# A change to a kernel

A Trainium2 kernel in Tile. Each change is traced through the code before it is run; then its result is given, and at the end why.

## The inputs

From the reference program:

~~~python
D_MODEL = 1024
BATCH = 1
SEQ = 1024
DEPTH = 2
DEC_BATCH = 1
DEC_SEQ = 512
PAST_LEN = 128
GRID_W = 64
BLOCK = 128
EPS = 1e-6
ROPE_THETA = 10000.0
A_HEADS = 8
A_KV_HEADS = 2
A_HEAD_DIM = 64
A_GROUP = A_HEADS // A_KV_HEADS
A_WIDTH = A_HEADS * A_HEAD_DIM
A_KV_WIDTH = A_KV_HEADS * A_HEAD_DIM
B_HEADS = 4
B_KEY_DIM = 64
B_VAL_DIM = 128
RET_CHUNK = 128
B_QK_WIDTH = B_HEADS * B_KEY_DIM
B_V_WIDTH = B_HEADS * B_VAL_DIM
C_HEADS = 16
C_KV_HEADS = 2
C_HEAD_DIM = 64
C_GROUP = C_HEADS // C_KV_HEADS
C_WIDTH = C_HEADS * C_HEAD_DIM
C_KV_WIDTH = C_KV_HEADS * C_HEAD_DIM
WINDOW = 128
REL_BUCKETS = 32
REL_MAX_DIST = 128
AB_SPLITS = [A_WIDTH, A_KV_WIDTH, A_KV_WIDTH, A_WIDTH, B_QK_WIDTH, B_QK_WIDTH, B_V_WIDTH, B_V_WIDTH]
AB_IN = sum(AB_SPLITS)
AB_OUT = A_WIDTH + B_V_WIDTH
C_IN = 2 * C_WIDTH + 2 * C_KV_WIDTH
C_OUT = C_WIDTH
N_EVEN = (DEPTH + 1) // 2
N_ODD = DEPTH // 2
kernel_name = 'hybrid_axial_retention_window_encoder'
F32 = jnp.float32
def setup_inputs(seed: int = 0) -> dict:
    key = jax.random.key(seed)
    ks = jax.random.split(key, 12)
    nrm = jax.random.normal
    base_decay = np.log(-np.log(1.0 - 2.0 ** (-5.0 - np.arange(B_HEADS)))).astype(np.float32)
    return {
        'x_prompt': nrm(ks[0], (BATCH, SEQ, D_MODEL), F32),
        'x_sample': nrm(ks[1], (DEC_BATCH, DEC_SEQ, D_MODEL), F32),
        'norm_g': 1.0 + 0.02 * nrm(ks[2], (DEPTH, D_MODEL), F32),
        'w_in_ab': nrm(ks[3], (N_EVEN, D_MODEL, AB_IN), F32) * (D_MODEL ** -0.5),
        'qk_norm_a': 1.0 + 0.02 * nrm(ks[4], (N_EVEN, 2, A_HEAD_DIM), F32),
        'ret_decay': jnp.asarray(base_decay) + 0.05 * nrm(ks[5], (N_EVEN, 2, B_HEADS), F32),
        'w_out_ab': nrm(ks[6], (N_EVEN, AB_OUT, D_MODEL), F32) * (AB_OUT ** -0.5),
        'w_in_c': nrm(ks[7], (N_ODD, D_MODEL, C_IN), F32) * (D_MODEL ** -0.5),
        'sink_c': 0.5 * nrm(ks[8], (N_ODD, C_HEADS), F32),
        'w_out_c': nrm(ks[9], (N_ODD, C_OUT, D_MODEL), F32) * (C_OUT ** -0.5),
        'rel_bias': 0.5 * nrm(ks[10], (REL_BUCKETS, C_HEADS), F32),
        'final_norm': 1.0 + 0.02 * nrm(ks[11], (D_MODEL,), F32),
    }
def setup_inputs(seed=0):
    import zlib
    import numpy as np
    out = dict(_drawn_inputs(seed))
    spreads = {}
    factors = {'norm_g': 3.317, 'qk_norm_a': 8.0, 'sink_c': 64.0, 'final_norm': 8.002}
    for name, (base, spread) in spreads.items():
        noise = np.random.default_rng([zlib.crc32(name.encode()), seed]).standard_normal(out[name].shape)
        drawn = base * np.exp(spread * noise) if base else spread * noise
        out[name] = __import__('jax').numpy.asarray(drawn.astype(out[name].dtype))
    for name, factor in factors.items():
        out[name] = (out[name] * factor).astype(out[name].dtype)
    return out
~~~

## The kernel

This version passes the check below. Parts that the changes do not touch are left out, as marked.

~~~python
import numpy as np
import concourse.bass as bass
import concourse.tile as tile
from concourse import mybir
from concourse.masks import make_identity
from concourse._compat import with_exitstack
F32 = mybir.dt.float32
F32R = mybir.dt.float32r
AF = mybir.ActivationFunctionType
ALU = mybir.AluOpType
AX = mybir.AxisListType
PSUM = bass.MemoryType.PSUM
DRAM = bass.MemoryType.DRAM
P = 128
D = 1024
KT = D // P
NB = 12
SEQS = ((0, 8), (8, 12))
NG = 3
GB = 4
CW = 256
ORDER = (2, 0, 1)
BLOCKS = tuple(t * GB + j for t in ORDER for j in range(GB))
PAIRS = tuple(b // 2 for b in BLOCKS[::2])
EPS = 1e-6
PRE_A = 23
POST_A = 2
LAG_B = 4
RATE_C, RATE_T = 3.40, 3.40
NEG = -1e30
@with_exitstack
def trunk_kernel(ctx, tc, x, xT, wab, woab, wc, woc, gT, qkg, ret, sink, relb, fng,
                 ropeA, ropeB, dist, kdist, qdist, onehot, wmask, out_p0, out_p1, out_s):
    nc = tc.nc
    dma = nc.sync.dma_start
    const = ctx.enter_context(tc.tile_pool(name="const", bufs=1))
    xp = ctx.enter_context(tc.tile_pool(name="xp", bufs=1))
    wp = ctx.enter_context(tc.tile_pool(name="wp", bufs=1))
    st = ctx.enter_context(tc.tile_pool(name="st", bufs=1))
    wk = ctx.enter_context(tc.tile_pool(name="wk", bufs=1))
    pp = ctx.enter_context(tc.tile_pool(name="pp", bufs=1, space=PSUM))
    dr = ctx.enter_context(tc.tile_pool(name="dr", bufs=1, space=DRAM))
    BUFS = dict(E=12, S4=3, S2=3, H=4, Q=8, T=2, O=2)
    SIZE = dict(E=512, S4=1024, S2=512, H=512, Q=512, T=512, O=512)
    def buf(tag, name, n=None, dt=F32):
        t = wk.tile([P, SIZE[tag]], dt, tag=tag, name=name, bufs=BUFS[tag])
        return t if n is None else t[:, :n]
    def ps_s(name):
        return pp.tile([P, 512], F32, tag="s", name=name, bufs=5)
    def ps_t(name):
        return pp.tile([P, 512], F32, tag="s", name=name, bufs=5)
    ring = dict(all=[0, 1, 2], fill=[0, 1, 2], out=[0, 1, 2], i=0)
    def ps_p(name, use="fill"):
        free = ring[use]
        ring["i"] = next(i % 3 for i in range(ring["i"] + 1, ring["i"] + 4) if i % 3 in free)
        return pp.tile([P, 512], F32, tag=f"pj{ring['i']}", name=name, bufs=1)
    def ps_any(name):
        return ps_p(name, "all")
    def small(name, n, bufs=2):
        return st.tile([P, n], F32, tag=name, name=name, bufs=bufs)
    order = mybir.DependencyInfo(mybir.DependencyClass.NoSync, mybir.DependencyReason.DATA)
    pace = dict(after=None, marks=[], lag=5)
    def mark(i):
        pace["marks"].append(i.ins.name)
    def paced(fn):
        m = pace["marks"]
        pace["after"] = m[-1 - pace["lag"]] if len(m) > pace["lag"] else None
        fn()
        pace["after"] = None
    def mm(ps, lhsT, rhs, start, stop):
        i = nc.tensor.matmul(ps, lhsT=lhsT, rhs=rhs, start=start, stop=stop)
        if pace["after"] is not None:
            tc.add_manual_dep(i.ins, pace["after"], order, reason="a filler keeps to its place in the pipeline")
            pace["after"] = None
        return i
    def bcast(ap, n):
        return bass.AP(ap.tensor, ap.offset, [[0, P], [1, n]])
    def rstd_of(ss, n, width, r=None):
        ms = small("ms", 8, 3)[:, :width]
        nc.vector.tensor_scalar(ms, ss, 1.0 / n, EPS, ALU.mult, ALU.add)
        if r is None:
            r = small("rstd", 8, 4)[:, :width]
        nc.gpsimd.tensor_tensor(r, ms, nhalf[:, :width], ALU.pow)
        return r
    def scale_pool(o, i, s):
        nc.gpsimd.tensor_scalar(o, i, s, 1.0, ALU.mult, ALU.mult)
    def split(hi, lo, src, scale, pool=False):
        if scale is None:
            nc.scalar.activation(hi, src, AF.Copy)
            nc.vector.tensor_tensor(lo, src, hi.bitcast(F32), ALU.subtract)
        else:
            if pool:
                scale_pool(hi, src, scale)
            else:
                nc.scalar.activation(hi, src, AF.Copy, scale=scale)
            nc.vector.scalar_tensor_tensor(lo, src, scale, hi.bitcast(F32), ALU.mult, ALU.subtract)
    X = {}
    def new_x(k, t):
        for s in "hl":
            X[s, k, t] = xp.tile([P, 512], F32R, tag=f"x{s}{k}{t}", name=f"x{s}{k}{t}")
    def split_x(src, k, t, scale, pool=False):
        new_x(k, t)
        split(X["h", k, t], X["l", k, t], src, scale, pool)
    def load_w(arr, c, tag, lo=None, hook=None, ks=range(KT), raws=None):
        ts = {}
        for i in (k // 2 for k in ks[::2]):
            if raws is None:
                raw = wp.tile([P, 2 * CW], F32, tag="wraw", name="wraw", bufs=2)
                dma(out=raw, in_=arr[c, :, 2 * i:2 * i + 2, :].rearrange("p k n -> p (k n)"))
            else:
                raw = raws[i]
            w = wp.tile([P, 2, 2 * CW], F32R, tag=tag, name=tag, bufs=4)
            nc.gpsimd.tensor_scalar(w[:, 0, :], raw, 1.0, 1.0, ALU.mult, ALU.mult)
            (lo or nc.gpsimd).tensor_tensor(w[:, 1, :], raw, w[:, 0, :].bitcast(F32), ALU.subtract)
            ts[i] = w
            if hook is not None:
                hook(i)
        def get(s, k, a=0, n=CW):
            o = (k % 2) * CW + a
            return ts[k // 2][:, s, o:o + n]
        return get
    def proj_tm_k(ps, w, b, k, ks=range(KT)):
        t, o = b // GB, (b % GB) * P
        xh, xl = X["h", k, t][:, o:o + P], X["l", k, t][:, o:o + P]
        mm(ps, xh, w(0, k), k == ks[0], False)
        mm(ps, xh, w(1, k), False, False)
        mm(ps, xl, w(0, k), False, k == ks[-1])
    def proj_tm(ps, w, b, ks=range(KT)):
        for k in ks:
            proj_tm_k(ps, w, b, k, ks)
    def proj_pair(w, b, name):
        ps = ps_any(name)
        for j in range(2):
            proj_tm(ps[:, j * CW:(j + 1) * CW], w, b + j)
        return ps
    def proj_fm_k(ps, w, a, t, k, ks=range(KT)):
        mm(ps, w(0, k, a, P), X["h", k, t], k == ks[0], False)
        mm(ps, w(0, k, a, P), X["l", k, t], False, False)
        mm(ps, w(1, k, a, P), X["h", k, t], False, k == ks[-1])
    def transpose(o, i):
        return nc.tensor.transpose(o, i, ident)
    def sumsq(src, acc):
        junk = buf("O", "junk", src.shape[-1])
        nc.scalar.activation(junk, src, AF.Square, accum_out=acc)
    def block_rstd(parts, r=None):
        ss = small("ss", 4, 4)[:, :len(parts)]
        for i, p in enumerate(parts):
            sumsq(p, ss[:, i:i + 1])
        tot = small("ssum", 1, 4)
        nc.vector.tensor_reduce(tot, ss, AX.X, ALU.add)
        return rstd_of(tot, D, 1, r)
    def to_x(blocks, t, layer):
        for k in range(KT):
            ps = ps_t("trx")
            for j in range(GB):
                transpose(ps[:, j * P:(j + 1) * P], blocks[j][k // 4][:, (k % 4) * P:(k % 4 + 1) * P])
            split_x(ps, k, t, g_sb[:, layer * KT + k:layer * KT + k + 1])
    def load_block(src, name, tag="E"):
        hs = []
        for i in range(2):
            h = buf(tag, f"{name}{i}")
            dma(out=h, in_=src[:, i * 512:(i + 1) * 512])
            hs.append(h)
        return hs
    stored, gated, owed = {}, set(), []
    def settle():
        while owed:
            owed.pop(0)()
    def gate_pieces(w, j, k, t, gd, od, scale):
        ps = ps_p("psg")
        for kk in range(KT):
            proj_fm_k(ps, w, j * P, t, kk)
            if kk == 3:
                settle()
            if kk < KT - 1:
                yield
        with tc.high_priority():
            if scale is None:
                th = z = buf("T", "th")
                src = ps
            else:
                src = z = buf("T", "gz")
                nc.vector.tensor_tensor(z, ps, scale(t), ALU.mult)
                th = buf("T", "th")
            nc.scalar.activation(th, src, AF.Tanh, scale=0.5)
            if scale is None:
                nc.vector.scalar_tensor_tensor(z, th, 1.0, src, ALU.add, ALU.mult)
            else:
                nc.gpsimd.tensor_scalar(th, th, 1.0, 1.0, ALU.add, ALU.mult)
                nc.gpsimd.tensor_tensor(z, th, z, ALU.mult)
        if stored.get((id(od), k, t)) == GB:
            o = buf("T" if scale is None else "Q", "go")
            dma(out=o, in_=od[k][t])
            gated.add((id(gd), k, t))
            def product():
                nc.gpsimd.tensor_tensor(z, z, o, ALU.mult)
                dma(out=gd[k][t], in_=z)
            owed.append(product)
        else:
            dma(out=gd[k][t], in_=z)
        yield
    def gate_stream(warr, c0, gd, od, chunks, scale=None):
        for c in chunks:
            w = load_w(warr, c0 + c, "wg")
            for t in ORDER:
                for j in range(2):
                    yield from gate_pieces(w, j, 2 * c + j, t, gd, od, scale)
        settle()
    class Fill:
        def __init__(self, gen, rate):
            self.gens, self.rate, self.acc = [gen], rate, 0.0
        def step(self):
            self.acc += self.rate
            while self.acc >= 1.0:
                self.acc -= 1.0
                paced(self.one)
        def one(self):
            while self.gens:
                try:
                    return next(self.gens[0])
                except StopIteration:
                    self.gens.pop(0)
        def rest(self):
            while self.gens:
                self.one()
    def stage(name):
        s = wp.tile([P, 2, 2 * CW], F32R, tag="wg", name=name, bufs=4)
        return s[:, 0, :].bitcast(F32), s[:, 1, :].bitcast(F32)
    def mix_fm(t, ks, od, gd):
        for k in ks:
            o, g = stage("mo")
            if (id(gd), k, t) in gated:
                dma(out=o, in_=gd[k][t])
            else:
                dma(out=o, in_=od[k][t])
                dma(out=g, in_=gd[k][t])
                nc.gpsimd.tensor_tensor(o, o, g, ALU.mult)
            split_x(o, k, t, 0.5)
            yield
    def out_proj_fm(t, warr, ks, res, dst, finish, prev, lo, keep=False):
        acc = buf("T", "acc")
        ys = []
        for c in range(4):
            w = load_w(warr, c, "w", lo, None, ks)
            for a in range(2):
                k = 2 * c + a
                y, sq = (buf("Q", "y"), stage("sq")[0]) if keep else stage("y")
                dma(out=y, in_=res(k))
                ys.append(y)
                ps = ps_p("pso")
                for kk in ks:
                    proj_fm_k(ps, w, a * P, t, kk, ks)
                    if kk != ks[-1]:
                        yield
                for side in ahead[:1] + (prev or []):
                    next(side, None)
                nc.vector.tensor_tensor(y, ps, y, ALU.add)
                if not keep:
                    dma(out=dst[k][t], in_=y)
                nc.scalar.activation(sq if k else acc, y, AF.Square)
                if k:
                    nc.gpsimd.tensor_tensor(acc, acc, sq, ALU.add)
                yield
        dg, one = stage("dg")
        nc.gpsimd.memset(one[:, :P], 1.0)
        ps = ps_s("ssq")
        for j in range(GB):
            mm(ps[:, j:j + 1], acc[:, j * P:(j + 1) * P], one[:, 0:1], True, True)
        r = rstd_of(ps[:, :GB], D, GB)
        ps = ps_s("R")
        for j in range(GB):
            nc.vector.tensor_scalar(dg[:, j * P:(j + 1) * P], ident, r[:, j:j + 1], None, ALU.mult)
            mm(ps[:, j * P:(j + 1) * P], one[:, :P], dg[:, j * P:(j + 1) * P], True, True)
        rb = buf("T", "rb")
        nc.scalar.activation(rb, ps, AF.Copy)
        yield
        def fin():
            for k in range(KT):
                y = ys[k]
                if not keep:
                    y = stage("yn")[0] if prev is None else buf("Q", "yn")
                    dma(out=y, in_=dst[k][t])
                finish(t, k, y, rb)
                yield
        if prev is None:
            late.append(fin())
        else:
            yield from fin()
    late, ahead = [], []
    def drain(gens):
        while gens:
            for _ in gens.pop():
                pass
    def out_proj(t, warr, ks, res, finish):
        def fetch(c):
            raws = {}
            for i in (k // 2 for k in ks[::2]):
                raws[i] = buf("E", "wraw")
                dma(out=raws[i], in_=warr[c, :, 2 * i:2 * i + 2, :].rearrange("p k n -> p (k n)"))
            return raws
        def convert(c, raws):
            return load_w(warr, c, "wg" if c % 2 else "w", nc.vector, None, ks, raws)
# ... lines 303 to 306 left out
        for c in range(4):
            w = ws[c]
            if c < 3:
                with tc.high_priority():
                    ws.append(convert(c + 1, raws))
                    raws = fetch(c + 2) if c < 2 else None
            for j in range(GB):
                ps = ps_any("pso")[:, :CW]
                proj_tm(ps, w, t * GB + j, ks)
                sl = x1[j][c // 2][:, (c % 2) * CW:(c % 2 + 1) * CW]
                with tc.high_priority():
                    nc.vector.tensor_tensor(sl, ps, sl, ALU.add)
        finish(t, x1)
    def scratch(name):
        return [[dr.tile([P, 512], F32, name=f"{name}{k}{t}")[:] for t in range(NG)] for k in range(KT)]
    o_ab, g_ab, o_c, g_c = scratch("oab"), scratch("gab"), scratch("oc"), scratch("gc")
    x1_d = {b: dr.tile([P, D], F32, name=f"x1d{b}")[:] for b in range(GB, 2 * GB)}
    x1T_d, x2T_d = scratch("x1T"), scratch("x2T")
    q_d = [[dr.tile([P, CW], F32, name=f"qd{g}_{b}")[:] for b in range(NB)] for g in range(2)]
    tabq_d = dr.tile([P, 1024], F32, name="tabqd")[:].rearrange("p (f b d) -> p f b d", f=2, b=8)
    brow_d = dr.tile([16, 512], F32, name="browd")[:]
    btab_d = dr.tile([16, P, 512], F32, name="btabd")[:]
    sp_d = {(n, g, i): dr.tile([P, 1024 if i == 0 else 512], F32, name=f"sp{n}{g}{i}")[:]
            for n in ("ak", "av", "ch", "cl", "cv") for g in range(2) for i in range(2)}
    ident = const.tile([P, P], F32, name="ident")
    make_identity(nc, ident)
    nhalf = const.tile([P, 8], F32, name="nhalf")
    nc.vector.memset(nhalf, -0.5)
    g_sb = const.tile([P, 3 * KT], F32, name="g_sb")
    lg = const.tile([P, 8], F32, name="lg")
    kdec = const.tile([P, 8], F32, name="kdec")
    cdec = const.tile([P, 8], F32, name="cdec")
    sink_s = const.tile([P, 16], F32, name="sink_s")
    rs = const.tile([P, NB], F32, name="rs")
    nc.vector.memset(rs, 0.0)
    def fetch_xt(t, k):
        xt = buf("Q", "xt")
        dma(out=xt, in_=xT[k][:, t * 512:(t + 1) * 512])
        return xt
    def load_xt(t, k, xt=None):
        split_x(fetch_xt(t, k) if xt is None else xt, k, t, g_sb[:, k:k + 1], t == 2)
    def block_stats(t):
        for b in range(t * GB, t * GB + GB):
            block_rstd(load_block(x[b], "xb", "H"), rs[:, b:b + 1])
# ... lines 351 to 353 left out
    for i in range(KT // 2):
        raws.append(buf("E", "wraw"))
        dma(out=raws[i], in_=wab[4, :, 2 * i:2 * i + 2, :].rearrange("p k n -> p (k n)"))
        xts += [fetch_xt(0, 2 * i), fetch_xt(0, 2 * i + 1)]
# ... lines 358 to 362 left out
    def rope_table(i):
        tab = buf("S4", "tab").rearrange("p (f b d) -> p f b d", f=2, b=8)
        dma(out=tab, in_=ropeA)
        qk = buf("E", "qkg_s", 128)
        dma(out=qk, in_=bcast(qkg[i:i + 1], 128))
        if i == 0:
            nc.vector.tensor_scalar(qk, qk, 0.125, None, ALU.mult)
        for f in range(2):
            nc.vector.tensor_tensor(tab[:, f], tab[:, f], qk[:, f * 64:f * 64 + 64].unsqueeze(1)
                                    .to_broadcast([P, 8, 64]), ALU.mult)
        return tab
    def rope_norm(z, tb, nh, pos, tab):
# ... lines 375 to 381 left out
        for f in range(2):
            nc.gpsimd.tensor_tensor(
                tb[:, :, :, f * 32:f * 32 + 32], z[:, :, :, (1 - f) * 32:(2 - f) * 32],
                sinb[:, :, f * 32:f * 32 + 32].unsqueeze(2).to_broadcast([P, 2, nh, 32]), ALU.mult)
        nc.vector.tensor_tensor(z, z, cosb.unsqueeze(2).to_broadcast([P, 2, nh, 64]), ALU.mult)
        nc.vector.tensor_tensor(z, z, tb, ALU.add)
    def seq_tiles(dt, *names):
        return [[buf("S4", n + "0", None, dt), buf("S2", n + "1", None, dt)] for n in names]
    def at(pair, b):
        return pair[0][:, b * P:(b + 1) * P] if b < 8 else pair[1][:, (b - 8) * P:(b - 7) * P]
    def group(pair, t):
        return pair[0][:, t * 512:(t + 1) * 512] if t < 2 else pair[1]
    def spill(pair, name):
        for i in range(2):
            dma(out=sp_d[name, 1, i], in_=pair[i].bitcast(F32))
    def unspill(pair, name, i):
        nc.gpsimd.dma_start(out=pair[i], in_=sp_d[name, 1, i])
    kv_raw = []
    for t in range(NG):
        pss = [(ps_any if t == 1 and j < 3 else ps_s)("pskv")[:, :CW] for j in range(GB)]
        for k in range(KT):
            for j in range(GB):
                proj_tm_k(pss[j], wkv, t * GB + j, k)
        for j in range(0, GB, 2):
            z = buf("E", "zkv")
            for i in range(2):
                nc.scalar.activation(z[:, i * CW:(i + 1) * CW], pss[j + i], AF.Copy)
            kv_raw.append(z.rearrange("p (b s h d) -> p b s h d", b=2, s=2, h=2))
        block_stats(t)
    dma(out=tabq_d, in_=rope_table(0))
# ... lines 412 to 431 left out
    def q_late(p):
        z, tb = buf("E", "zq"), buf("H", "tbq")
        for j in range(2):
            dma(out=z[:, j * CW:(j + 1) * CW], in_=q_d[0][2 * p + j])
        tab = buf("Q", "tabs", 256).rearrange("p (f b d) -> p f b d", f=2, b=2)
        pos = (2 * p) % 8
        dma(out=tab, in_=tabq_d[:, :, pos:pos + 2, :])
        rope_norm(z.rearrange("p (b h d) -> p b h d", b=2, h=4), tb, 4, 0, tab)
        for j in range(2):
            dma(out=q_d[0][2 * p + j], in_=z[:, j * CW:(j + 1) * CW])
    def kv_pair(p):
        z = kv_raw[p]
        for j in range(2):
            nc.scalar.activation(z[:, j], z[:, j], AF.Copy, scale=rs[:, 2 * p + j:2 * p + j + 1])
        k = z[:, :, 0]
        rope_norm(k, buf("H", "tbk", 256), 2, (2 * p) % 8, rk)
    def kv_group(t):
# ... lines 449 to 454 left out
        for i in range(2):
            r0, r1 = 64 * i, 64 - 64 * i
            split(ks[i][r0:r0 + 64], ks[i][r1:r1 + 64], pt[r0:r0 + 64], None)
            for p in range(2):
                v = kv_raw[t * 2 + p][:, :, 1, i, :]
                vb = vs[i][:, p * CW:(p + 1) * CW].rearrange("p (b s d) -> p b s d", b=2, s=2)
                nc.scalar.activation(vb[:, :, 0], v, AF.Copy)
                nc.vector.tensor_tensor(vb[:, :, 1], v, vb[:, :, 0].bitcast(F32), ALU.subtract)
            for n, v in (("ak", ks[i]), ("av", vs[i])):
                dma(out=group((sp_d[n, i, 0], sp_d[n, i, 1]), t), in_=v.bitcast(F32))
    dma(out=lg, in_=bcast(ret, 8))
# ... lines 466 to 468 left out
    dma(out=kd_s, in_=kdist)
    nc.vector.tensor_tensor(kdec, kd_s, lg, ALU.mult)
    nc.scalar.activation(kdec, kdec, AF.Exp)
    nc.scalar.activation(cdec, lg, AF.Exp, scale=float(P))
    dma(out=sink_s, in_=bcast(sink, 16))
    dist_s = buf("T", "dist_s", 256).rearrange("p (a i) -> p a i", a=2)
    dma(out=dist_s, in_=dist)
    qd_s = buf("T", "qd_s", 256).rearrange("p (a i) -> p a i", a=2)
    dma(out=qd_s, in_=qdist)
# ... lines 478 to 483 left out
    for p in range(NB // 2):
        for _ in range(8):
            next(q0)
        kv_pair(p)
        if p % 2:
            kv_group(p // 2)
    ropeb = buf("S4", "ropeb").rearrange("p (f b d) -> p f b d", f=2, b=8)
    dma(out=ropeb, in_=ropeB)
    qdec = buf("S4", "qdec").rearrange("p (h a i) -> p h a i", h=4, a=2)
    for h in range(4):
        for i in range(2):
            nc.scalar.activation(qdec[:, h, i], qd_s[:, i], AF.Exp, scale=lg[:, 4 * i + h:4 * i + h + 1])
    def v4(t):
        return t.rearrange("p (b i) -> p b i", b=GB)
    def b_proj(w, b0):
        zs = []
        for j in range(0, GB, 2):
            ps = proj_pair(w, b0 + j, "psb")
            z = buf("E", "z")
            for i in range(2):
                nc.scalar.activation(z[:, i * CW:(i + 1) * CW], ps[:, i * CW:(i + 1) * CW], AF.Copy,
                                     scale=rs[:, b0 + j + i:b0 + j + i + 1])
            zs.append(z.rearrange("p (b d) -> p b d", b=2))
        return zs
    bmarks = []
    def retention(h, w, b0, b1):
        n = b1 - b0
        stt = buf("S4" if n == 8 else "S2", "stt").rearrange("p (b e) -> p b e", e=P)
        nc.gpsimd.memset(stt[0:64, 0, :], 0.0)
        nc.gpsimd.memset(stt[64:128, n - 1, :], 0.0)
        kvs = [ps_s("kv").rearrange("p (b e) -> p b e", e=P) for _ in range(n // GB)]
        parts = list(range(0, n, GB))
        tiles = []
        for i0 in parts:
# ... lines 518 to 520 left out
            for j in range(0, GB, 2):
                z = zs[j // 2]
                cosb, sinb = (ropeb[:, f, i0 + j:i0 + j + 2, :] for f in range(2))
                for i in range(2):
                    zi = z[:, :, i * 64:(i + 1) * 64]
                    nc.vector.tensor_tensor(ta[:, j:j + 2, i * 64:i * 64 + 64], zi, cosb, ALU.mult)
                    for f in range(2):
                        nc.gpsimd.tensor_tensor(
                            tb[:, j:j + 2, i * 64 + f * 32:i * 64 + f * 32 + 32], zi[:, :, (1 - f) * 32:(2 - f) * 32],
                            sinb[:, :, f * 32:f * 32 + 32], ALU.mult)
# ... lines 531 to 540 left out
            qT, kT = v4(buf("H", "qT")), v4(buf("H", "kT"))
            nc.gpsimd.memset(kT[64:128], 0.0)
            nc.scalar.activation(qT, pt, AF.Copy)
            nc.scalar.activation(kT[0:64], pt[64:128], AF.Copy)
# ... lines 545 to 549 left out
            for j in range(GB):
                mm(kvs[i0 // GB][:, j, :], kfb[:, j, :], vs[j], True, True)
                i = mm(pss[:, j, :], kT[:, j, :], qT[:, j, :], True, True)
            bmarks.append(i.ins.name)
            sT = v4(buf("E", "sT"))
            nc.vector.scalar_tensor_tensor(sT, pss, 0.125, mrel[:, h].unsqueeze(1).to_broadcast([P, GB, P]),
                                           ALU.mult, ALU.mult)
            tiles.append((vs, qfb, sT))
        return lambda: retain(h, b0, n, parts, tiles, stt, kvs)
    def retain(h, b0, n, parts, tiles, stt, kvs):
# ... lines 560 to 565 left out
        for i0, (vs, qfb, sT) in zip(parts, tiles):
# ... lines 567 to 579 left out
            for j in range(GB):
                transpose(v4(pt)[:, j, :], on[:, j, :])
            oT = buf("H", "oT")
            nc.scalar.activation(oT, pt, AF.Copy)
            dma(out=o_ab[4 + h][(b0 + i0) // GB], in_=oT)
            stored[id(o_ab), 4 + h, (b0 + i0) // GB] = GB
    def bias_table():
        oh = buf("H", "oh")
        dma(out=oh[:32], in_=onehot)
        rb = buf("H", "rb", 16)
        dma(out=rb[:32], in_=relb)
        wm = buf("H", "wm")
        dma(out=wm[:16], in_=wmask)
        pb = ps_s("pb")
        mm(pb[:16], rb[:32], oh[:32], True, True)
        nc.vector.tensor_tensor(wm[:16], pb[:16], wm[:16], ALU.add)
        dma(out=brow_d, in_=wm[:16])
        dma(out=btab_d, in_=bass.AP(brow_d.tensor, brow_d.offset, [[512, 16], [0, P], [1, 512]]))
    tail = lambda: None
    for h in range(4):
        w = ws[h]
        if h < 3:
            ws.append(load_w(wab, h + 1, "w" if h % 2 else "wg"))
        for (b0, b1) in SEQS:
            tail, last = retention(h, w, b0, b1), tail
            last()
            if 1 <= 2 * h + (b0 > 0) <= NB // 2:
                q_late(PAIRS[2 * h + (b0 > 0) - 1])
    class Back:
        def __init__(self, eget, n, vget, od, k0, t, j, gd):
            self.n, self.eget, self.vget, self.od, self.k0, self.t, self.j = n, eget, vget, od, k0, t, j
            self.e, self.gd = {}, gd
            self.po = None
        def T(self, kb):
            pt = ps_t("pte")
            for h in range(4):
                i = transpose(pt[:, h * P:(h + 1) * P], self.eget(h, kb))
            mark(i)
            self.e[kb] = eh, el = buf("H", "eh", None, F32R), buf("H", "el", None, F32R)
            split(eh, el, pt, None)
        def PV(self, kb):
            if kb == 0:
                self.po = ps_p("po", "out")
            po = self.po
            eh, el = self.e[kb]
            mm(po, self.vget(kb), eh, kb == 0, False)
            mm(po, self.vget(kb), el, False, kb == self.n - 1)
            if kb < self.n - 1:
                return
            with tc.high_priority():
                self.evac(po)
        def evac(self, po):
            lo = buf("O", "olo")[:64].rearrange("p (h q) -> p h q", h=4)
            nc.scalar.activation(lo, po[64:128].rearrange("p (h q) -> p h q", h=4), AF.Copy)
            oT = buf("O", "oT", 256).rearrange("p (a q) -> p a q", a=2)
            pov = po[0:64].rearrange("p (a c q) -> p a c q", a=2, c=2)
            lov = lo.rearrange("p (a c) q -> p a c q", c=2)
            for c in range(2):
                nc.vector.tensor_tensor(oT[64 * c:64 * c + 64], pov[:, :, c, :], lov[:, :, c, :], ALU.add)
            if self.gd is not None:
                return self.mix(oT)
            for a in range(2):
                dma(out=self.od[self.k0 + a][self.t][:, self.j * P:(self.j + 1) * P], in_=oT[:, a, :])
                key = id(self.od), self.k0 + a, self.t
                stored[key] = stored.get(key, 0) + 1
        def mix(self, oT):
            g = buf("Q", "gq", 256) if self.od is o_ab else stage("gq")[0][:, :256]
            g = g.rearrange("p (a q) -> p a q", a=2)
            sl = slice(self.j * P, (self.j + 1) * P)
            for a in range(2):
                dma(out=g[:, a, :], in_=self.gd[self.k0 + a][self.t][:, sl])
            nc.gpsimd.tensor_tensor(oT, oT, g, ALU.mult)
            for a in range(2):
                k = self.k0 + a
                if self.j == 0:
                    new_x(k, self.t)
                split(X["h", k, self.t][:, sl], X["l", k, self.t][:, sl], oT[:, a, :], 0.5)
    def pipeline(units, prep, front, cap, frees, rate, fill, hook, before=None):
        n = len(units)
        st_ = dict(u=0, gen=None, live=0)
        ctxs, backs, pend = {0: prep(units[0])}, {}, []
        def advance():
            u = st_["u"]
            if u >= n:
                return False
            if st_["gen"] is None:
                st_["gen"] = front(units[u], ctxs.pop(u))
                if u + 1 < n:
                    ctxs[u + 1] = prep(units[u + 1])
                st_["need"] = next(st_["gen"])
            if st_["live"] + st_["need"] > cap:
                return False
            st_["live"] += st_["need"]
            try:
                st_["need"] = next(st_["gen"])
            except StopIteration as e:
                backs[u] = e.value
                st_["u"], st_["gen"] = u + 1, None
            return True
        credit = 0.0
        for u in range(n):
            while u not in backs:
                advance()
                if before is not None and backs:
                    before()
                    before = None
            back = backs.pop(u)
            for kb in range(back.n):
                back.T(kb)
                st_["live"] -= frees(kb, back.n)
                credit = min(credit + rate(back.n), 4.0)
                while credit >= 1.0 and advance():
                    credit -= 1.0
                fill.step()
                for f in pend:
                    f()
                pend = [lambda bk=back, kb=kb: bk.PV(kb)]
                if kb == 0:
                    hook(units[u])
        for f in pend:
            f()
    def prep_a(u):
        g, b = u
        qd = buf("Q", "qd")
        q4 = qd.rearrange("p (h c d) -> p h c d", h=4, c=2)
        for c in range(2):
            dma(out=q4[:, :, c, :], in_=q_d[g][b].rearrange("p (h d) -> p h d", h=4))
        pt = ps_t("ptq")
        for h in range(4):
            transpose(pt[:, h * P:(h + 1) * P], qd[:, h * P:(h + 1) * P])
        qh, ql = buf("Q", "qh", None, F32R), buf("Q", "ql", None, F32R)
        split(qh, ql, pt, None)
        return qh, ql
    R = []
    def rbuild():
        R.extend((buf("S4", "R0"), buf("S2", "R1")))
        ones = buf("H", "ones", P)
        nc.vector.memset(ones, 1.0)
        for t in range(NG):
            ps = ps_s("R")
            dg = buf("T", "dg")
            for j in range(GB):
                b = t * GB + j
                nc.vector.tensor_scalar(dg[:, j * P:(j + 1) * P], ident, rs[:, b:b + 1], None, ALU.mult)
                mm(ps[:, j * P:(j + 1) * P], ones, dg[:, j * P:(j + 1) * P], True, True)
            nc.scalar.activation(group(R, t), ps, AF.Copy)
    def fill_a():
        yield from q_pieces_a(1, load_w(wab, 6, "w"), rq1, True)
        rbuild()
        bias_table()
        yield from gate_stream(wab, 7, g_ab, o_ab, (2, 3, 1, 0), lambda t: group(R, t))
    kv_a = {}
    def load_a(name, g, b):
        i = 0 if b < 8 else 1
        if (name, g, i) not in kv_a:
            kv_a[name, g, i] = buf(("S4", "S2")[i], name, None, F32R)
            nc.gpsimd.dma_start(out=kv_a[name, g, i], in_=sp_d[name, g, i])
        return kv_a[name, g, i]
    def front_a(u, ctx):
# ... lines 739 to 743 left out
        K = load_a("ak", g, b)
# ... lines 745 to 747 left out
        for h in range(4):
            yield nh
            ss = []
            nm2 = small("nm2", 2, 4)
            for c in range(nh):
# ... lines 753 to 756 left out
                nc.vector.tensor_reduce(nm2[:, c:c + 1] if nh == 2 else nm[:, h:h + 1], s, AX.X, ALU.max, negate=True)
                ss.append(s)
                if c < nh - 1:
                    yield 0
            if nh == 2:
                nc.vector.tensor_tensor(nm[:, h:h + 1], nm2[:, 0:1], nm2[:, 1:2], ALU.min)
            eh = [buf("E", "e") for c in range(nh)]
            for c in range(nh):
                nc.scalar.activation(eh[c], ss[c], AF.Exp, bias=nm[:, h:h + 1], accum_out=l[:, h, c:c + 1])
            if nh == 2:
                nc.vector.tensor_tensor(rl[:, h:h + 1], l[:, h, 0:1], l[:, h, 1:2], ALU.add)
# ... lines 768 to 770 left out
            for c in range(nh):
                scale_pool(eh[c], eh[c], rl[:, h:h + 1])
            es.append(eh)
        return Back(lambda h, kb: es[h][kb // 4][:, (kb % 4) * P:(kb % 4 + 1) * P], s1 - s0,
                    lambda kb: load_a("av", g, b)[:, kb * P:(kb + 1) * P], o_ab, 2 * g, t, j,
                    g_ab if g == 1 and t < 2 else None)
    def fin_fm(t, k, y, rb):
        nc.gpsimd.tensor_tensor(y, y, rb, ALU.mult)
        split_x(y, k, t, g_sb[:, KT + k:KT + k + 1])
    KS_A = (0, 1, 4, 5, 6, 7, 2, 3)
    def hook_a(u):
        g, b = u
        if g == 1 and b in (BLOCKS[GB], BLOCKS[2 * GB]):
            t = 2 if b == BLOCKS[GB] else 0
            if t == 2:
                late.clear()
                fill.rest()
                fill.rate = 2.00
            drain(ahead)
            if t:
                drain([mix_fm(t, KS_A, o_ab, g_ab)])
            ahead.append(mix_fm(0 if t else 1, KS_A[:6], o_ab, g_ab))
            fill.gens.append(out_proj_fm(t, woab, KS_A, lambda k: xT[k][:, t * 512:(t + 1) * 512], x1T_d, fin_fm,
                                         None if t else late, None))
    rq1 = buf("S4", "tab").rearrange("p (f b d) -> p f b d", f=2, b=8)
    dma(out=rq1, in_=tabq_d)
    ring.update(fill=[0, 1], out=[2])
    fill = Fill(fill_a(), 240 / 110.0)
    def begin():
        for _ in range(PRE_A):
            fill.one()
        tail()
        for _ in range(POST_A):
            fill.one()
    pipeline([(g, b) for g in range(2) for b in BLOCKS], prep_a, front_a, BUFS["E"],
             lambda kb, n: 4 if kb % 4 == 3 else 0, lambda n: 2.0, fill, hook_a, begin)
    drain(ahead)
    fill.rest()
    ring.update(fill=[0, 1, 2], out=[0, 1, 2])
    def norm_ab(t, x1):
        for j, hs in enumerate(x1):
            for i in range(2):
                dma(out=x1_d[t * GB + j][:, i * 512:(i + 1) * 512], in_=hs[i])
            r = block_rstd([hs[0], hs[1][:, :CW], hs[1][:, CW:]])
            for h in hs:
                scale_pool(h, h, r)
        x1_ab.extend(x1)
# ... lines 818 to 832 left out
    for i in (1, 0):
        KH, KL, V = seq_tiles(F32R, "KH", "KL", "V")
# ... lines 835 to 848 left out
    def q_pieces(w, j, t, qst):
        ps = ps_p("psq")
        for k in range(KT):
            proj_fm_k(ps, w, j * P, t, k)
            if k < KT - 1:
                yield
        for e in range(2):
            r0, r1 = 64 * e, 64 - 64 * e
            q = qst[2 * j + e]
            split(q[r0:r0 + 64], q[r1:r1 + 64], ps[r0:r0 + 64], 0.125)
        yield
    k_c, v_c = {0: (KH, KL)}, {0: (V,)}
    qs = {}
    bias_c = {}
    class FillC:
        def __init__(self):
            self.gates, self.cur, self.acc, self.more = gate_stream(wc, 5, g_c, o_c, range(4)), iter(()), 0.0, []
        def fill_set(self, n):
            if n < 4 * NG:
                c, t = n // NG, ORDER[n % NG]
                if n % NG == 0:
                    self.w = load_w(wc, 1 + c, "w")
                qs[n] = [buf("Q", f"qs{h}", None, F32R) for h in range(4)]
            for j in range(2):
                if n < 4 * NG:
                    yield from q_pieces(self.w, j, t, qs[n])
                if n > 0:
                    for _ in range(9):
                        if next(self.gates, self) is not self:
                            yield
        def start(self, n):
            for _ in self.cur:
                pass
            self.cur = self.fill_set(n)
            self.rate = RATE_C if n < 11 else RATE_T
        def step(self):
            self.acc += self.rate
            while self.acc >= 1.0:
                self.acc -= 1.0
                paced(self.one)
        def one(self):
            if next(self.cur, self) is self:
                while self.more and next(self.more[0], self) is self:
                    self.more.pop(0)
        def rest(self):
            for _ in self.cur:
                pass
            while self.more:
                self.one()
    fillc = FillC()
    fillc.start(0)
    def prep_c(u):
        pass
    def load_bias(c):
        if c not in bias_c:
            bias_c[c] = [buf("E", "bias", 384) for h in range(4)]
            for h in range(4):
                dma(out=bias_c[c][h], in_=bass.AP(btab_d.tensor, btab_d.offset + (4 * c + h) * P * 512 + 127,
                                                  [[511, P], [1, 384]]))
    def load_c(c, names, out):
        if c // 2 not in out:
            out[c // 2] = seq_tiles(F32R, *names)
            for i in range(2):
                for pair, n in zip(out[c // 2], names):
                    unspill(pair, n, i)
        return out[c // 2]
    def vget_c(c, kb):
        return at(load_c(c, ("cv",), v_c)[0], kb)
    def front_c(u, ctx):
        c, b = u
        t, j = b // GB, b % GB
        if j == 0:
            fillc.start(c * NG + ORDER.index(t) + 1)
        load_bias(c)
        KH, KL = load_c(c, ("ch", "cl"), k_c)
        bias = bias_c[c]
        s0, s1 = (0, 8) if b < 8 else (8, 12)
        k0, k1 = max(b - 1, s0), min(b + 2, s1)
        nk = (k1 - k0) * P
        bo = (k0 - b + 1) * P
        mx, nm, l, se, rl = (small(n, 8 if n == "l" else 4) for n in ("mx", "nm", "l", "se", "rl"))
        yield 4
        es = [buf("E", "ec", 384) for h in range(4)]
        i = 0 if b < 8 else 1
        rr = slice((k0 - 8 * i) * P, (k1 - 8 * i) * P)
        for h in range(4):
            s = ps_s("sc")[:, :nk]
            q = qs[c * NG + ORDER.index(t)][h][:, j * P:(j + 1) * P]
            mm(s, q, KH[i][:, rr], True, False)
            mm(s, q, KL[i][:, rr], False, True)
            nc.vector.tensor_tensor_reduce(es[h][:, :nk], s, bias[h][:, bo:bo + nk], 1.0,
                                           sink_s[:, 4 * c + h:4 * c + h + 1], ALU.add, ALU.max, mx[:, h:h + 1])
            if h % 2:
                p = slice(h - 1, h + 1)
                nc.vector.tensor_scalar(nm[:, p], mx[:, p], -1.0, None, ALU.mult)
                for a in (h - 1, h):
                    nc.scalar.activation(es[a][:, :nk], es[a][:, :nk], AF.Exp, bias=nm[:, a:a + 1],
                                         accum_out=l[:, a:a + 1])
                nc.vector.tensor_tensor(se[:, p], sink_s[:, 4 * c + h - 1:4 * c + h + 1], nm[:, p], ALU.add)
                nc.scalar.activation(se[:, p], se[:, p], AF.Exp)
                nc.vector.tensor_tensor(l[:, p], l[:, p], se[:, p], ALU.add)
                nc.vector.reciprocal(rl[:, p], l[:, p])
                for a in (h - 1, h):
                    scale_pool(es[a][:, :nk], es[a][:, :nk], rl[:, a:a + 1])
            if h < 3:
                yield 0
        return Back(lambda h, kb: es[h][:, kb * P:(kb + 1) * P], k1 - k0, lambda kb: vget_c(c, k0 + kb), o_c, 2 * c, t, j,
                    g_c if (c, t) == (3, 1) else None)
    def fin_out(t, k, y, rb):
        nc.vector.scalar_tensor_tensor(y, y, g_sb[:, 2 * KT + k:2 * KT + k + 1], rb, ALU.mult, ALU.mult)
        dma(out=(out_p0, None, out_s)[t][k], in_=y)
    KS_C = tuple(range(KT))
    def hook_c(u):
        c, b = u
        if c == 3 and b in (BLOCKS[GB], BLOCKS[2 * GB]):
            t = 2 if b == BLOCKS[GB] else 0
            for _ in fillc.gates:
                pass
            if t == 2:
                late.clear()
            drain(ahead)
            drain([mix_fm(t, KS_C if t else KS_C[6:], o_c, g_c)])
            ahead.append(mix_fm(0 if t else 1, KS_C[:6], o_c, g_c))
            fillc.more.append(out_proj_fm(t, woc, KS_C, lambda k: x1T_d[k][t], x2T_d, fin_out, None if t else late, nc.vector, t == 0))
    pipeline([(c, b) for c in range(4) for b in BLOCKS], prep_c, front_c, BUFS["E"] - 4,
             lambda kb, n: 4 if kb == n - 1 else 0, lambda n: 3.5, fillc, hook_c)
    drain(ahead)
    fillc.rest()
    fn = buf("S4", "fn")
    dma(out=fn, in_=bcast(fng, D))
    def fin_c(t, x2):
        for j, hs in enumerate(x2):
            r = block_rstd([hs[0], hs[1][:, :CW], hs[1][:, CW:]])
            nc.gpsimd.tensor_tensor(hs[0], hs[0], fn[:, :512], ALU.mult)
            nc.vector.scalar_tensor_tensor(hs[1], hs[1], r, fn[:, 512:], ALU.mult, ALU.mult)
            nc.scalar.activation(hs[0], hs[0], AF.Copy, scale=r)
            for i, h in enumerate(hs):
                dma(out=out_p1[j][:, i * 512:(i + 1) * 512], in_=h)
    out_proj(1, woc, KS_C, lambda b: x1_d[b], fin_c)
def _constants():
    perm = np.concatenate([np.arange(0, 64, 2), np.arange(1, 64, 2)])
    f16 = (10000.0 ** (-np.arange(16) / 16)).astype(np.float32)
    f32 = (10000.0 ** (-np.arange(32) / 32)).astype(np.float32)
    pos = np.arange(1024)
    angA = np.concatenate([(pos // 64).astype(np.float32)[:, None] * f16,
                           (pos % 64).astype(np.float32)[:, None] * f16], axis=1)
    angB = pos.astype(np.float32)[:, None] * f32
    def table(a):
        a = a.astype(np.float64)
        c, s = np.cos(a), np.sin(a)
        t = np.stack([np.concatenate([c, c], 1), np.concatenate([-s, s], 1)]).astype(np.float32)
        return np.ascontiguousarray(t.reshape(2, 8, P, 64).transpose(2, 0, 1, 3))
# ... lines 1001 to 1014 left out
def _chunks(w, cols):
    w = w[:, cols] if cols is not None else w
    n = w.shape[1] // CW
    return np.ascontiguousarray(w.reshape(KT, P, n, CW).transpose(2, 1, 0, 3))
def kernel(x_prompt, x_sample, norm_g, w_in_ab, qk_norm_a, ret_decay, w_out_ab, w_in_c, sink_c, w_out_c,
           rel_bias, final_norm):
    import concourse.bacc as bacc
    from concourse.bass_utils import run_bass_kernel_spmd
    A = np.asarray
    perm, consts = _constants()
    r = np.arange
    qa, ka, va, ga, qb, kb, vb, gb = 0, 512, 640, 768, 1280, 1536, 1792, 2304
    cols = []
    for h in range(4):
        cols += [qb + 64 * h + perm, kb + 64 * h + perm, vb + 128 * h + r(128)]
    cols += [ka + perm, ka + 64 + perm, va + r(128)]
    for h in range(8):
        cols.append(qa + 64 * h + perm)
    cols += [ga + r(512), gb + r(512)]
    cols = np.concatenate(cols)
# ... lines 1035 to 1056 left out
    for name in ["x", "xT", "wab", "woab", "wc", "woc", "gT", "qkg", "ret", "sink", "relb", "fng",
# ... lines 1058 to 1060 left out
        args.append(nc.dram_tensor(f"in_{name}", a.shape, mybir.dt.from_np(a.dtype), kind="ExternalInput").ap())
    for n, shape in (("out_p0", (KT, P, 512)), ("out_p1", (GB, P, D)), ("out_s", (KT, P, 512))):
        args.append(nc.dram_tensor(n, shape, F32, kind="ExternalOutput").ap())
    with tile.TileContext(nc, schedule_with_timeline_sim=True) as tc:
        trunk_kernel(tc, *args)
    res = run_bass_kernel_spmd(nc, [arrays], core_ids=[0])
# ... lines 1067 to 1070 left out
~~~

## The check

Each version is built for the chip and then run in the instruction-level simulator with its race detector on. The run must end, and the outputs must be finite and agree with the reference within bounds. A version can fail by a data race, a semaphore race, a deadlock, NaN or inf, wrong values, a read of memory that it has not written, or a refusal by the build. The simulator fills memory that was never written with NaN and refuses most reads of bytes that still belong to an earlier tile. Tile gives a tile its slot at its first write; tiles of one tag take their slots in the order in which the code first writes them, while other ready work may be reordered; a deadlock over slots is found when the kernel is built. The race detector takes semaphore waits and drains, with what follows from them, as order. Queue order serves between TensorE's matmuls and transposes, except in the row-tile case below; on another engine it does not order a compute instruction's write after an earlier compute instruction's read, whatever the distance. It also counts as data races, when nothing orders them, two engines on one PSUM bank and 32-partition quadrant, reads included; two matmuls from different row tiles of one tiling mode into one bank and quadrant; and two Pool instructions in which different Q7 cores both read or both write the same 16 partitions, the cores being counted from each operand's start partition. A wait on an engine's compute instruction covers its earlier compute instructions. Most reads of SBUF or PSUM bytes last written under another tensor's name are refused, padding included.

## Change 1, to the kernel above

~~~diff
--- before.py
+++ after.py
@@ -229,8 +229,8 @@
     def mix_fm(t, ks, od, gd):
         for k in ks:
             o, g = stage("mo")
-            if (id(gd), k, t) in gated:
-                dma(out=o, in_=gd[k][t])
+            if gd is None or (id(gd), k, t) in gated:
+                dma(out=o, in_=(od if gd is None else gd)[k][t])
             else:
                 dma(out=o, in_=od[k][t])
                 dma(out=g, in_=gd[k][t])
@@ -611,6 +611,8 @@
             self.e, self.gd = {}, gd
             self.po = None
         def T(self, kb):
+            if kb == 1 and self.gd is not None:
+                self.load_gates()
             pt = ps_t("pte")
             for h in range(4):
                 i = transpose(pt[:, h * P:(h + 1) * P], self.eget(h, kb))
@@ -638,17 +640,26 @@
                 nc.vector.tensor_tensor(oT[64 * c:64 * c + 64], pov[:, :, c, :], lov[:, :, c, :], ALU.add)
             if self.gd is not None:
                 return self.mix(oT)
+            self.store(oT)
+        def store(self, oT):
             for a in range(2):
                 dma(out=self.od[self.k0 + a][self.t][:, self.j * P:(self.j + 1) * P], in_=oT[:, a, :])
                 key = id(self.od), self.k0 + a, self.t
                 stored[key] = stored.get(key, 0) + 1
+        def load_gates(self):
+            if self.od is o_c and (self.k0, self.t) == (6, 1):
+                g = stage("gq")[0][:, :256]
+            else:
+                g = buf("Q" if self.od is o_ab else "T", "gq", 256)
+            self.g = g.rearrange("p (a q) -> p a q", a=2)
+            for a in range(2):
+                dma(out=self.g[:, a, :], in_=self.gd[self.k0 + a][self.t][:, self.j * P:(self.j + 1) * P])
         def mix(self, oT):
-            g = buf("Q", "gq", 256) if self.od is o_ab else stage("gq")[0][:, :256]
-            g = g.rearrange("p (a q) -> p a q", a=2)
             sl = slice(self.j * P, (self.j + 1) * P)
-            for a in range(2):
-                dma(out=g[:, a, :], in_=self.gd[self.k0 + a][self.t][:, sl])
-            nc.gpsimd.tensor_tensor(oT, oT, g, ALU.mult)
+            if self.od is o_c and (self.k0, self.t) != (6, 1):
+                nc.gpsimd.tensor_tensor(oT, oT, self.g, ALU.mult)
+                return self.store(oT)
+            nc.vector.tensor_tensor(oT, oT, self.g, ALU.mult)
             for a in range(2):
                 k = self.k0 + a
                 if self.j == 0:
@@ -872,10 +883,9 @@
             for j in range(2):
                 if n < 4 * NG:
                     yield from q_pieces(self.w, j, t, qs[n])
-                if n > 0:
-                    for _ in range(9):
-                        if next(self.gates, self) is not self:
-                            yield
+                for _ in range(9):
+                    if next(self.gates, self) is not self:
+                        yield
         def start(self, n):
             for _ in self.cur:
                 pass
@@ -953,7 +963,7 @@
             if h < 3:
                 yield 0
         return Back(lambda h, kb: es[h][:, kb * P:(kb + 1) * P], k1 - k0, lambda kb: vget_c(c, k0 + kb), o_c, 2 * c, t, j,
-                    g_c if (c, t) == (3, 1) else None)
+                    g_c)
     def fin_out(t, k, y, rb):
         nc.vector.scalar_tensor_tensor(y, y, g_sb[:, 2 * KT + k:2 * KT + k + 1], rb, ALU.mult, ALU.mult)
         dma(out=(out_p0, None, out_s)[t][k], in_=y)
@@ -967,8 +977,8 @@
             if t == 2:
                 late.clear()
             drain(ahead)
-            drain([mix_fm(t, KS_C if t else KS_C[6:], o_c, g_c)])
-            ahead.append(mix_fm(0 if t else 1, KS_C[:6], o_c, g_c))
+            drain([mix_fm(t, KS_C if t else KS_C[6:], o_c, None)])
+            ahead.append(mix_fm(0 if t else 1, KS_C[:6], o_c, None))
             fillc.more.append(out_proj_fm(t, woc, KS_C, lambda k: x1T_d[k][t], x2T_d, fin_out, None if t else late, nc.vector, t == 0))
     pipeline([(c, b) for c in range(4) for b in BLOCKS], prep_c, front_c, BUFS["E"] - 4,
              lambda kb, n: 4 if kb == n - 1 else 0, lambda n: 3.5, fillc, hook_c)
~~~

### Trace

1. Hunks in order.
   - `mix_fm`: with `gd is None` it loads `od[k][t]` alone into `o`.
   - `Back.T`: at `kb == 1` it calls `load_gates`.
   - `evac` / `store` / `load_gates` / `mix`: the gate tile `gq` is filled at T(1), not at evac. Its tag is Q for o_ab, wg for o_c (6,1), and T (2 slots) otherwise. For other o_c units the product is made on Pool and stored to o_c; elsewhere the multiply moves to VectorE.
   - `fill_set`: set 0 also runs 2 x 9 gate steps.
   - `front_c`: `gd` is always g_c.
   - `hook_c`: passes None to both `mix_fm` calls.

2. Are the gates in g_c before they are loaded? A `gate_pieces` run is 8 `next` calls: seven yields for kk 0..6, then kk 7, the evacuation and a yield. A set spends 18 calls where a (c, t) pair needs 16. `start(n + 1)` exhausts set n inside the front of unit group n, so 18(n+1) >= 16(n+1) calls precede its T(1). First group: 18 >= 16. Middle, n=5: 108 >= 96. The last is covered too, since 198 >= 192 by set 10. `stored` cannot be GB for such a piece, so the plain `dma(out=gd[k][t], in_=z)` runs. The writer precedes the reader.

3. Is T(1) early enough in phase A? Only g=1, t<2 units carry g_ab. At kb 0 of the first of them `hook_a` calls `fill.rest()`, and T(1) comes after it. Q then holds at most two qh/ql pairs, one qd, one gq and one yn: 7 of 8. Closed.

4. Values in C: `store` writes oT*g, and `mix_fm(..., None)` splits it with 0.5, as the product path did. For c=3, t=1 (k0 6) the tile goes straight to X. Every C unit has n = 2 or 3, so T(1) always runs. VectorE's oT and g both start at partition 0 and are fp32 in SBUF, which is legal; Pool touches no PSUM here.

5. wg: four gate weight tiles fill its four slots, and `stage("gq")` runs only for (6,1), after `for _ in fillc.gates`. For c=3, t=0, tag T holds gq beside acc or rb, two in all. The last of these gq tiles is mixed in `pend`, ahead of the second hook. Closed.

6. T with gates still running: `T=2`. The users are gq(u), from T(1) of u until mix(u), and `th`, at the end of a gate piece. In code order gq(u) is mixed at kb 0 of u+1, before gq(u+1), so no more than two seem live. That counts code order only. Does mix(u) ever wait for a later gate piece? It needs po, and po comes from `ps_p`, which rotates over pj0..pj2 with `bufs=1` whether or not the old tile is finished. The printed ring in C is `fill=[0, 1, 2], out=[0, 1, 2]`.

7. Set boundaries. `advance` creates the front of u+2 (and so calls `start`) once u+1's front is done. At the last step of u-1 credit is 4 and four advances finish front u+1. At (u, kb 0) credit 3.5 creates front u+2, then the cap of 8 stops it. For c=1 the first unit is b=8, number 3, so set 4 starts at (6, kb 0) of c=0. Gate calls before it: 4 x 18 = 72 = 9 x 8, so there is no partial piece.

8. Set 4 by pieces: 0-7 are q; 8-15 a whole gate piece; 16 is the first call of a new one, G; 17-24 are q; 25-31 the rest of G, with its evacuation at 31. Fills give 3.40 pieces per step. n is 3, 2, 2, 3 for b = 6, 7, 8, 9. Steps: 0-2 are b=6; 3-4 b=7; 5-6 b=8; 7-9 b=9.
   With a carry below 1, after 4 fills at most 14 pieces are done and after 5 exactly 17. So G opens in step 4, and the next q bank opens in step 5.
   After 9 fills at most 31 pieces are done, so piece 31, the 32nd, falls in step 9.

9. Banks in that window. Step 4 fill: G takes tag i. Step 4 `PV(0)` of b=7 takes i+1. Step 5: psq takes i+2. Step 6: `PV(0)` of b=8 takes i+3, the tag of G, still unfinished. So po(8) cannot be written until G is evacuated. In the earlier kernel this only delays: G's later matmuls do not need po(8) and `th` has a free T slot.

10. T in the same window. First writes in code order: gq(8) at T(1), step 6; gq(9) at T(1), step 8; th(G) in the fill of step 9. No gate piece ends between them. All three are tag T, as c=1 is not (6,1).
    - gq(8) is freed by `nc.gpsimd.tensor_tensor(oT, oT, self.g, ALU.mult)` of b=8, which needs po(8).
    - po(8) needs the bank of G, freed after `nc.scalar.activation(th, src, AF.Tanh, scale=0.5)` and the following read of ps.
    - th(G) needs a T slot, behind gq(8) and gq(9) in tag order. gq(9) is freed by the mix of b=9, whose PV follows po(8) through tag reuse.
    The cycle closes: gq(8) -> po(8) -> G -> th(G) -> gq(8).

11. Could `tc.high_priority()` let th(G) pass gq(9)? First writes within a tag keep code order, so no. Does shifting the set start by a step save it? Starting at the last step of b=5 puts G's start at (7,0), before po(7), and its end in the fill of (9,1), after gq(9): the same cycle. The next drain comes no earlier than (9,2) in that case. The window holds.

12. Weighing: data, write order and operand legality hold. The ring wrap of po onto an open gate bank, joined to a two-slot T now held by gq from T(1), gives a slot cycle near the c=0 to c=1 boundary. It rests on counted steps and on the printed ring; partly left-out lines before `fillc` do not show another ring setting. The forecast is a deadlock over slots found at build.

Verdict before the run: it deadlocks (chance of passing: 23 in 100).

### Result

The version deadlocked.

~~~text
DeadlockException: Deadlock detected!
Tile ch0_14108 (needed by I-14112, InstDMACopy from kernel.py::398) is waiting for a slot of tag 'S4' of pool 'wk' (bufs=3); all of that tag's slots are held by KH0_11081, KL0_11083, V0_11085.
Tile po_12987 (needed by I-12988, InstMatmult from kernel.py::71) is waiting for a slot of tag 'pj2' of pool 'pp' (bufs=1); all of that tag's slots are held by psg_12884.
Tile eh_12995 (needed by I-12997, InstActivation from kernel.py::89) is waiting for a slot of tag 'H' of pool 'wk' (bufs=4); all of that tag's slots are held by eh_12896, eh_12936, el_12897, el_12937.
Tile th_13104 (needed by I-13105, InstActivation from kernel.py::185) is waiting for a slot of tag 'T' of pool 'wk' (bufs=2); all of that tag's slots are held by gq_12928, gq_13027.
Tile cv1_14435 (needed by I-14437, InstDMACopy from kernel.py::398) is waiting for a slot of tag 'S2' of pool 'wk' (bufs=3); all of that tag's slots are held by V1_11086, ch1_14109, cl1_14111.
Tile pte_13182 (needed by I-13183, InstMatmult from kernel.py::141) is waiting for a slot of tag 's' of pool 'pp' (bufs=5); all of that tag's slots are held by pte_12990, pte_13030, pte_13054, pte_13117, pte_13161.
Tile psg_13354 (needed by I-13355, InstMatmult from kernel.py::71) is waiting for a slot of tag 'pj1' of pool 'pp' (bufs=1); all of that tag's slots are held by psg_13108.
Tile wraw_13617 (needed by I-13618, InstDMACopy from kernel.py::109) is waiting for a slot of tag 'wraw' (without tag= or offset=, a tile's tag is its name) of pool 'wp' (bufs=2); all of that tag's slots are held by wraw_13607, wraw_13612.
Tile w_13609 (needed by I-13610, InstTensorScalarPtr from kernel.py::113) is waiting for a slot of tag 'w' (without tag= or offset=, a tile's tag is its name) of pool 'wp' (bufs=4); all of that tag's slots are held by w_12166, w_12171, w_12176, w_12181.
If the tiles on a line above must be live at the same time, raise bufs= for their tag or give some of them another tag.
[cut]
~~~

## Trying a fix

Steps 9 and 10 found this fault: po_12987 waits for pj2, held by psg_12884 (G), while th_13104 waits for tag T, held by gq_12928 and gq_13027. The repair must keep po off open filler banks and keep filler rotation independent of po; the other lines are consistent with that stall.

~~~diff
--- before.py
+++ after.py
@@ -53,6 +53,8 @@
     def ps_p(name, use="fill"):
         free = ring[use]
-        ring["i"] = next(i % 3 for i in range(ring["i"] + 1, ring["i"] + 4) if i % 3 in free)
-        return pp.tile([P, 512], F32, tag=f"pj{ring['i']}", name=name, bufs=1)
+        n = next(i % 3 for i in range(ring["i"] + 1, ring["i"] + 4) if i % 3 in free)
+        if len(free) > 1:
+            ring["i"] = n
+        return pp.tile([P, 512], F32, tag=f"pj{n}", name=name, bufs=1)
     def ps_any(name):
         return ps_p(name, "all")
@@ -907,4 +909,5 @@
                 self.one()
     fillc = FillC()
+    ring.update(fill=[0, 1], out=[2])
     fillc.start(0)
     def prep_c(u):
~~~

With po alone on pj2, gq can be mixed without waiting for an unfinished gate. At most one q or gate bank is open when another filler opens, so alternating pj0 and pj1 avoids it. T needs two tiles in code order, including acc and rb. The rotation also changes in phase A, where a single filler is open at a time. Remaining risks are left-out users of the ring, and the longer life of gq in wg near the end. Chance of passing: 80 in 100.

The patched version passed the check.

The run confirms that both hunks together pass the check; neither was tested alone, the new rotation in phase A included, and the patched version was not run on a chip. The patch cures the fault and keeps all of change 1. It gives up the fillers' third bank in the C pipeline, and successive po tiles share one bank, so each waits for the last one's evacuation. The try's "must" is too strong: a tag of its own for `gq`, which the message also suggests, would let th(G) have its slot, though that was not tried and its SBUF space was not checked. That a single filler is open at a time in phase A rests partly on left-out lines, those of `q_pieces_a`.

## Why change 1 failed

A slot wait is safe only if the release that it needs does not depend on the waiting tile. Within a tag, slots go in code order, so a gq placed before an open gate piece's `th` can hold that `th` back. That is harmless while the release of gq does not need something that the piece holds until `th` is written, such as its bank. The wrap in `ps_p`, with `bufs=1`, made it need that bank. Before the change the wrap only delayed, because no gq used tag T.

On a chip. The build stops while the instructions are being ordered, so no program exists and nothing reaches a chip.

The trace in hindsight. The forecast was right, by the reported cause. Steps 9 and 10 decided it, and both hold.

The recount agrees: set 4 has 16 + 18 = 34 pieces; nine fills give at most 31, ten at least 34, so the evacuating piece falls in the tenth.

The deadlock settles step 12's doubt about an unseen ring setting, since po did wait on a psg bank. The patched version passed once po had a bank of its own and the fillers a rotation of their own, which bears out the bank edge of the cycle. That the stuck units are b=8 and b=9 of c=1 is likely, not printed.

To carry over. When a prefetch moves into a shared small-`bufs` tag, list that tag's first writes in code order. Then check whether an open producer's evacuation, which needs that tag, comes after enough tiles to fill the tag's slots, and whether the release of those tiles needs, directly or through other waits, something that the producer still holds. Here that was its PSUM bank.
